# A change to a kernel

A Trainium2 kernel in Tile for eight cores. Each change is traced through the code before it is run; then its result is given, and at the end why.

## The inputs

From the reference program:

~~~python
D_MODEL = 1024
BATCH = 1
SEQ = 512
DEPTH = 1
D_PLE = 256
D_MIX = 2 * D_MODEL
GM_WIDTH = D_MIX // 2
GM_HEADS = 8
GM_HEAD_DIM = GM_WIDTH // GM_HEADS
GM_CHUNK = 128
SSD_WIDTH = D_MIX - GM_WIDTH
SSD_HEAD_DIM = 64
SSD_HEADS = SSD_WIDTH // SSD_HEAD_DIM
SSD_GROUPS = 2
SSD_HEADS_PER_GROUP = SSD_HEADS // SSD_GROUPS
SSD_STATE = 128
SSD_CONV = 4
SSD_CHUNK = 128
D_FF = 4 * D_MODEL
EPS = 1e-6
GM_COLS = 2 * GM_WIDTH
SSD_CONV_CH = SSD_WIDTH + 2 * SSD_GROUPS * SSD_STATE
SSD_COLS = SSD_WIDTH + SSD_CONV_CH + SSD_HEADS
D_IN_PROJ = GM_COLS + SSD_COLS
kernel_name = "hybrid_gmlp_ssd_parallel_heads"
_drawn_inputs = setup_float32
def setup_float32(seed: int = 0) -> dict:
    key = jax.random.key(0)
    ks = jax.random.split(key, 24)
    f32 = jnp.float32
    nrm = lambda k, shape, scale: jax.random.normal(k, shape, f32) * scale
    gain = lambda k, shape: 1.0 + 0.05 * jax.random.normal(k, shape, f32)
    dt_init = jnp.exp(jax.random.uniform(ks[14], (DEPTH, SSD_HEADS), f32,
                                         np.log(1e-3).astype(np.float32), np.log(1e-1).astype(np.float32)))
    return {
        "x": jax.random.normal(ks[0], (BATCH, SEQ, D_MODEL), f32),
        "p": jax.random.normal(ks[1], (DEPTH, BATCH, SEQ, D_PLE), f32),
        "norm_mix_g": gain(ks[2], (DEPTH, D_MODEL)),
        "w_in": nrm(ks[3], (DEPTH, D_MODEL, D_IN_PROJ), D_MODEL ** -0.5),
        "gm_v_norm_g": gain(ks[4], (DEPTH, GM_WIDTH)),
        "gm_ws": nrm(ks[5], (DEPTH, GM_HEADS, GM_CHUNK, GM_CHUNK), GM_CHUNK ** -0.5),
        "gm_bs": gain(ks[6], (DEPTH, GM_HEADS, GM_CHUNK)),
        "gm_out_norm_g": gain(ks[7], (DEPTH, GM_WIDTH)),
        "ssd_conv_w": nrm(ks[8], (DEPTH, SSD_CONV, SSD_CONV_CH), SSD_CONV ** -0.5),
        "ssd_conv_b": nrm(ks[9], (DEPTH, SSD_CONV_CH), 0.02),
        "ssd_dt_bias": dt_init + jnp.log(-jnp.expm1(-dt_init)),
        "ssd_a_log": jnp.log(jax.random.uniform(ks[10], (DEPTH, SSD_HEADS), f32, 1.0, 16.0)),
        "ssd_d": gain(ks[11], (DEPTH, SSD_HEADS)),
        "ssd_norm_g": gain(ks[12], (DEPTH, SSD_WIDTH)),
        "w_out": nrm(ks[13], (DEPTH, D_MIX, D_MODEL), D_MIX ** -0.5),
        "norm_mlp_g": gain(ks[15], (DEPTH, D_MODEL)),
        "w_ff1": nrm(ks[16], (DEPTH, D_MODEL, D_FF), D_MODEL ** -0.5),
        "w_ff2": nrm(ks[17], (DEPTH, D_FF, D_MODEL), D_FF ** -0.5),
        "ple_norm_g": gain(ks[18], (DEPTH, D_MODEL)),
        "w_ple_gate": nrm(ks[19], (DEPTH, D_MODEL, D_MODEL), D_MODEL ** -0.5),
        "w_ple_proj": nrm(ks[20], (DEPTH, D_PLE, D_MODEL), D_PLE ** -0.5),
        "final_norm_g": gain(ks[21], (D_MODEL,)),
    }
def setup_float32(seed=0):
    import zlib
    import numpy as np
    out = dict(_drawn_inputs(seed))
    spreads = {}
    factors = {'gm_v_norm_g': 4.006, 'ssd_conv_b': 3.87, 'ple_norm_g': 25.791, 'gm_bs': 5.083}
    for name, (base, spread) in spreads.items():
        noise = np.random.default_rng([zlib.crc32(name.encode()), seed]).standard_normal(out[name].shape)
        drawn = base * np.exp(spread * noise) if base else spread * noise
        out[name] = __import__('jax').numpy.asarray(drawn.astype(out[name].dtype))
    for name, factor in factors.items():
        out[name] = (out[name] * factor).astype(out[name].dtype)
    return out
def setup_inputs():
    return {k: jnp.asarray(v).astype(jnp.bfloat16) for k, v in setup_float32(0).items()}
~~~

## The kernel

This version passes the check below. Parts that the changes do not touch are left out, as marked.

~~~python
import concourse.bass as bass
import concourse.tile as tile
from concourse import mybir
ALL = ("core_a", "core_b", "hbm")
BF = mybir.dt.bfloat16
F32 = mybir.dt.float32
AF = mybir.ActivationFunctionType
OP = mybir.AluOpType
EPS = 1e-6
SEGS = [(0, 256), (256, 256)]
PIECES = [[(0, 2), (2, 2)], [(0, 2), (2, 1), (3, 1)]]
def input_shard_spec():
# ... lines 13 to 26 left out
def kernel(tc, ins, outs):
    nc = tc.nc
    out = outs[0]
    V, S, G, T, Y = nc.vector, nc.scalar, nc.gpsimd, nc.tensor, nc.sync
    from contextlib import ExitStack
    ctx = ExitStack()
    with ctx:
        W = ctx.enter_context(tc.sbuf_pool(name="w", bufs=1))
        D = ctx.enter_context(tc.sbuf_pool(name="d", bufs=2))
        PS = ctx.enter_context(tc.psum_pool(name="ps", bufs=1))
        def psum(name, long=False):
            return PS.tile([128, 512], F32, name=name, tag="pa" if long else "ps", bufs=3 if long else 5)
# ... lines 39 to 56 left out
        grp_v = V.partition_id() // 4
# ... lines 58 to 61 left out
        def bc(ap, shape):
            return ap.to_broadcast(shape)
        ident = W.tile([128, 128], BF, name="ident")
        V.memset(ident[:], 0.0)
        G.affine_select(out=ident[:], in_=ident[:], compare_op=OP.not_equal, fill=1.0, base=0,
                        pattern=[[-1, 128]], channel_multiplier=1)
        ones = W.tile([128, 256], BF, name="ones")
        V.memset(ones[:], 1.0)
        epst = W.tile([128, 1], F32, name="epst")
        V.memset(epst[:], EPS)
        onec = W.tile([128, 1], F32, name="onec")
        V.memset(onec[:], 1.0)
        c256 = W.tile([128, 1], BF, name="c256")
# ... lines 75 to 80 stand in the diff
        wk = {k: W.tile([128, 8, 128], BF, name=f"w{k}", tag=f"w{k}") for k in ("u", "z", "x")}
        wbc = W.tile([128, 8, 2, 32], BF, name="wbc")
        cst = W.tile([128, 128], BF, name="cst")
        gmr = W.tile([8, 128], BF, name="gmr")
        V.memset(cst[:], 0.0)
        def row(ap):
            return ap.rearrange("o (r c) -> (o r) c", c=128)
        S.dma_start(out=gmr[:], in_=row(ins["norm_mix_g"][:, :]))
        for c in range(4):
            Y.dma_start(out=xt[c][:], in_=x_d[c * 128 : c * 128 + 128, :])
        hd = W.tile([128, 2, 2], BF, name="hd")
        S.preload_act_table_set("natural_log_exp_and_others")
        pid = Y.partition_id()
        grp = pid // 4
        Y.dma_start(out=wv[:, :, 0:128], in_=w_in[:, :, bass.ds(pid * 128 + 1024, 128)])
        Y.dma_start(out=wv[:, :, 128:130], in_=w_in[:, :, bass.ds(pid * 2 + 4608, 2)])
        cw, cb = ins["ssd_conv_w"][0], ins["ssd_conv_b"]
        for j in range(2):
            Y.dma_start(out=wbc[:, :, j, :], in_=w_in[:, :, bass.ds(pid * 32 + 4096 + 256 * j, 32)])
        for j, (o, off) in enumerate(((pid, 0), (grp, 1024), (grp, 1280))):
# ... lines 101 to 107 stand in the diff
        ws = W.tile([128, 128], BF, name="ws")
        bsr = W.tile([128, 128], BF, name="bsr")
        V.memset(bsr[:], 0.0)
        G.dma_start(out=hd[:, 0, :], in_=ins["ssd_dt_bias"][0].partition_broadcast(128))
        G.dma_start(out=hd[:, 1, :], in_=ins["ssd_a_log"][0].partition_broadcast(128))
        G.dma_start(out=cst[8:9, :], in_=ins["gm_out_norm_g"][:, :])
        G.dma_start(out=cst[9:10, :], in_=ins["ssd_norm_g"][:, :])
        G.dma_start(out=cst[24:32, :], in_=row(ins["ple_norm_g"][:, :]))
        G.dma_start(out=cst[47:48, :], in_=ins["norm_mlp_g"][:, :])
# ... lines 117 to 121 left out
        pre = W.tile([128, 3, 515], BF, name="pre")
# ... lines 123 to 130 left out
        V.memset(pre[:, :, 0:3], 0.0)
        def selectors():
            V.reduce_sum(q32[:], ident[:].rearrange("p (a n) -> p n a", n=32), axis=mybir.AxisListType.X)
            V.tensor_scalar(Q[:], bc(q32[:].unsqueeze(1), [128, 4, 32]), 1.0 / 1024, None, OP.mult)
            V.reduce_sum(e16[:], ident[:].rearrange("p (r t) -> p t r", t=16), axis=mybir.AxisListType.X)
            for j in range(2):
                V.tensor_copy(E[:, j, 16 * j : 16 * j + 16], e16[:])
        state = W.tile([128, 128], F32, name="state")
        prevp = [W.tile([128, 2, 128], BF, name=f"prevp{c}") for c in range(4)]
        xdtp = [W.tile([128, 2, 2, 128], BF, name=f"xdtp{i}") for i in range(NS)]
        for t in prevp[1:] + xdtp:
            V.memset(t[:], 0.0)
        xo = W.tile([128, 4, 128], BF, name="xo")
# ... lines 144 to 156 stand in the diff
        pt = [W.tile([32, 256], BF, name=f"pt{i}") for i in range(NS)]
        gfin = W.tile([128, 256], BF, name="gfin")
        def after(dma, ins_):
            tc.add_manual_dep(dma.ins, ins_.ins.name,
                              mybir.DependencyInfo(mybir.DependencyClass.Sync, mybir.DependencyReason.DATA),
                              reason="keep the DMA queues free for the exchange")
        w2d = ins["w_ff2"][0].rearrange("(c p) n -> p c n", p=128)
        def load_w2(j, on):
            after(Y.dma_start(out=w2[:, 2 * j : 2 * j + 2, :], in_=w2d[:, 2 * j : 2 * j + 2, :]), on)
        def load_pt():
            for i, (t0, n) in enumerate(SEGS):
                pd = ins["p"][0, 0][t0 : t0 + n, :].rearrange("(n r) d -> n (r d)", r=8)
                Y.dma_start(out=pt[i][:], in_=pd[:, bass.ds(pid * 256, 256)])
        wgd = ins["w_ple_gate"][0].rearrange("(c p) n -> p c n", p=128)
        def load_wp(on):
            after(Y.dma_start(out=wp[:], in_=ins["w_ple_proj"][0].rearrange("(c p) n -> p c n", p=128)), on)
        def load_wg(j, on):
            if j < 2:
                for k in (2 * j, 2 * j + 1):
                    wg[k] = W.tile([128, 1024], BF, name=f"wg{k}", tag=f"xw{k}")
                    after(Y.dma_start(out=wg[k][:], in_=wgd[:, k, :]), on)
            else:
                t = W.tile([128, 2, 1024], BF, name=f"wgp{j}")
                wg[2 * j], wg[2 * j + 1] = t[:, 0, :], t[:, 1, :]
                after(Y.dma_start(out=t[:], in_=wgd[:, 2 * j : 2 * j + 2, :]), on)
        def load_gfin():
            for q in range(4):
                Y.dma_start(
                    out=gfin[32 * q : 32 * q + 32, :],
                    in_=ins["final_norm_g"][256 * q : 256 * q + 256].partition_broadcast(32),
                )
        wup = psum("wup")
# ... lines 189 to 191 left out
        cps = psum("cps")
        T.matmul(cps[:, 0:8], lhsT=gmr[:], rhs=ident[0:8, 0:8], start=True, stop=True)
        gmix = W.tile([128, 8], F32, name="gmix")
        V.tensor_copy(gmix[:], cps[:, 0:8])
        xT = W.tile([128, 8, 512], BF, name="xT")
        xtp = {}
        def warm(ps, n, o=0):
# ... lines 199 to 201 left out
        rs = W.tile([128, 4], F32, name="rs")
# ... lines 203 to 209 left out
        def x_rs():
            S.activation(rs[:], ss[:], AF.Ln, bias=epst[:], scale=1.0 / 1024)
            S.activation(rs[:], rs[:], AF.Exp, scale=-0.5)
        dg = W.tile([128, 4, 128], BF, name="dg")
        def x_diag():
            G.tensor_tensor(dg[:], bc(ident[:].unsqueeze(1), [128, 4, 128]), bc(rs[:].unsqueeze(2), [128, 4, 128]), OP.mult)
        def x_row():
            rp = psum("rrp")
            T.matmul(rp[:], lhsT=ones[:, 0:128], rhs=dg[:].rearrange("p c t -> p (c t)"), start=True, stop=True)
            R["rrp"] = rp
        def x_rowc():
            S.copy(rrow[:], R["rrp"][:])
        def x_turn(c, w=0):
            for hf in range(2):
                tp = xtp[c, hf] = psum("xtp", hf == 1)
                if hf == 0:
                    warm(tp, w)
                for k in range(4):
                    kc = hf * 4 + k
                    T.matmul(tp[:, k * 128 : k * 128 + 128], lhsT=xt[c][:, kc * 128 : kc * 128 + 128],
                             rhs=ident[:], start=True, stop=True)
        def x_evac(c, hf, on_act):
            tp = xtp[c, hf]
            if not on_act:
                V.tensor_tensor(xT[:, hf * 4 : hf * 4 + 4, c * 128 : c * 128 + 128],
                                tp[:].rearrange("p (k t) -> p k t", k=4),
                                bc(gmix[:, 4 * hf : 4 * hf + 4].unsqueeze(2), [128, 4, 128]), OP.mult)
            else:
                for k in range(4 * hf, 4 * hf + 4):
                    S.activation(xT[:, k, c * 128 : c * 128 + 128], tp[:, (k % 4) * 128 : (k % 4) * 128 + 128],
                                 AF.Copy, scale=gmix[:, k : k + 1])
        colf = W.tile([128, 48], F32, name="colf")
        goa, gob, gple, gmlp = colf[:, 8:9], colf[:, 9:10], colf[:, 24:32], colf[:, 47:48]
        colh = W.tile([128, 15], F32, name="colh")
        gobh = W.tile([128, 1], F32, name="gobh")
        sel = W.tile([128, 3], BF, name="sel")
        mT = W.tile([128, 128], BF, name="mT")
        diag = W.tile([128, 3, 4, 128], BF, name="diag")
# ... lines 248 to 258 stand in the diff
        def prepare_a():
            R["wps"] = psum("wps")
            T.matmul(R["wps"][:, 0:128], lhsT=ws[:], rhs=ident[:], start=True, stop=True)
        def prepare_b():
            wps = R["wps"]
            V.tensor_scalar(gobh[:], gob, 0.5, None, OP.mult)
            V.tensor_scalar(sel[:], ident[:, 36:47:5], 0.5, None, OP.mult)
            V.tensor_tensor(mT[:], wps[:, 0:128], U[:], OP.mult)
            dcf = W.tile([128, 1], F32, name="dcf")
            V.tensor_copy(dcf[:], dch[:])
            V.tensor_scalar(dd[:], ident[:], dcf[:], None, OP.mult)
        R = {}
# ... lines 271 to 275 left out
        def proj_v(i, w=0):
            t0, n = SEGS[i]
            vps = psum("vps", True)
            warm(vps, w)
            for c in range(2):
                for k in range(8):
                    T.matmul(vps[:, c * 256 : c * 256 + 130],
                             lhsT=xT[:, k, t0 + c * 128 : t0 + c * 128 + 128], rhs=wv[:, k, :],
                             start=k == 0, stop=k == 7)
            v3 = vps[:].rearrange("p (c f) -> p c f", c=2)
            return v3
        def dt_raw(i, v3):
            for c in range(2):
                V.scalar_tensor_tensor(dtr[:, 2 * i + c, :], v3[:, c, 128:130], rs[:, 2 * i + c : 2 * i + c + 1], hd[:, 0, :],
                                       OP.mult, OP.add)
        def decay_rates():
            S.activation(At[:], hd[:, 1, :], AF.Exp)
            V.tensor_scalar(At[:], At[:], -1.0, None, OP.mult)
        def steps_a(i):
# ... lines 295 to 298 left out
            S.activation(ab[:], ab[:], AF.Exp)
            S.activation(ab[:], ab[:], AF.Ln, bias=onec[:])
            R["sab", i] = ab
        def steps_b(i):
            hs = slice(2 * i, 2 * i + 2)
            d8, ab = dtr[:, hs, :], R["sab", i]
            V.scalar_tensor_tensor(dt[:, hs, :], d8, 0.0, ab[:], OP.max, OP.add)
            Ab = bc(At[:].unsqueeze(1), [128, 2, 2])
            hi = dhi[:, 4 * i : 4 * i + 4].rearrange("p (c h) -> p c h", h=2)
            V.tensor_tensor(hi, dt[:, hs, :], Ab, OP.mult)
            V.tensor_tensor(dA[:, hs, :], dt[:, hs, :], Ab, OP.mult)
            V.tensor_tensor(dlob[:, 4 * i : 4 * i + 4].rearrange("p (c h) -> p c h", h=2), dA[:, hs, :], hi, OP.subtract)
        def proj_bc():
            bp = psum("bcp")
            for c in range(4):
# ... lines 314 to 319 stand in the diff
            bcast(bcr, bs[:], repeat="R p f -> S p R f")
        def bc_turn(j):
# ... lines 322 to 339 stand in the diff
                T.matmul(ps[:, t0 : t0 + n], lhsT=wk["u"][:, kc, :], rhs=xT[:, kc, t0 : t0 + n], start=kc == 0, stop=kc == 7)
        un = D.tile([128, 512], F32, name="un", tag="k2a")
        def norm_u(ps, i):
            t0, n = SEGS[i]
            V.tensor_tensor(un[:, t0 : t0 + n], ps[:, t0 : t0 + n], rrow[:, t0 : t0 + n], OP.mult)
        def gelu_u(i):
            t0, n = SEGS[i]
            S.activation(gu[:, t0 : t0 + n], un[:, t0 : t0 + n], AF.Gelu)
        def Pm(k, i, ks=range(8)):
            t0, n = SEGS[i]
            if ks[0] == 0:
                R["pp", k, i] = psum("pps", k == "z")
            for kc in ks:
                T.matmul(R["pp", k, i][:, 0:n], lhsT=wk[k][:, kc, :], rhs=xT[:, kc, t0 : t0 + n], start=kc == 0, stop=kc == 7)
        def Pe(k, i):
            t0, n = SEGS[i]
            if k == "z":
                R["zn", i] = D.tile([128, n], F32, name="zn", tag="k1b")
                dst = R["zn", i][:]
            else:
                dst = pre[:, "xbc".index(k), 3 + t0 : 3 + t0 + n]
            V.tensor_tensor(dst, R["pp", k, i][:, 0:n], rrow[:, t0 : t0 + n], OP.mult)
        def P(k, i):
            Pm(k, i)
            Pe(k, i)
        def silu_z(i):
            n = SEGS[i][1]
            zs = D.tile([128, n], BF, name="zs")
            if i == 0:
                th = D.tile([128, n], BF, name="zth", tag="cth1")
                S.activation(th[:], R["zn", i][:], AF.Tanh, scale=0.5)
                V.scalar_tensor_tensor(zs[:], th[:], 1.0, R["zn", i][:], OP.add, OP.mult)
            else:
                S.activation(zs[:], R["zn", i][:], AF.Silu)
            R["zs", i] = zs
        def Cvm(k, i):
            t0, n = SEGS[i]
            j = "xbc".index(k)
            cp = R["cp", k, i] = psum("cvp")
            for tap in range(4):
                T.matmul(cp[:, 0:n], lhsT=diag[:, j, tap, :], rhs=pre[:, j, t0 + tap : t0 + tap + n],
                         start=tap == 0, stop=tap == 3 and i > 0)
            a = R[k, i] = D.tile([128, n], BF, name=f"a{k}")
            if i == 0:
                T.matmul(cp[:, 0:n], lhsT=cst[:], rhs=bc(sel[:, j : j + 1], [128, n]), start=False, stop=True)
                th = R["th", k] = D.tile([128, n], BF, name="cth", tag=f"cth{j % 2}")
                S.activation(th[:], cp[:, 0:n], AF.Tanh)
            else:
                S.activation(a[:], cp[:, 0:n], AF.Silu, bias=colf[:, 36 + 5 * j : 37 + 5 * j], scale=2.0)
        def Cve(k):
            cp = R["cp", k, 0]
            V.scalar_tensor_tensor(R[k, 0][:], R["th", k][:], 1.0, cp[:, 0 : SEGS[0][1]], OP.add, OP.mult)
        def Cv(k, i):
            Cvm(k, i)
            if i == 0:
                Cve(k)
        def unscaled(i, nm):
            p, g = R["yp" + nm, i]
            yu = R["yu" + nm, i] = D.tile([128, 256], BF, name="yu" + nm)
            V.tensor_tensor(yu[:], p, g, OP.mult)
        def stats_sq(i, nm):
            sq = R["sq" + nm, i] = D.tile([128, 256], BF, name="sq" + nm)
            S.activation(sq[:], R["yu" + nm, i][:], AF.Square, scale=0.5 if i == 0 and nm == "b" else 1.0)
        def stats(i, nm):
            sq = R["sq" + nm, i]
            sp = psum("sp" + nm, True)
            for c in range(2):
                T.matmul(sp[:, c : c + 1], lhsT=sq[:, c * 128 : c * 128 + 128], rhs=ones[:, 0:1], start=True, stop=True)
            so = D.tile([128, 2], F32, name="so" + nm)
            op = V.tensor_scalar(so[:], sp[:, 0:2], 1.0 / 1024 if nm == "a" else 1.0 / 512, None, OP.mult)
            bcast((stA if nm == "a" else stB)[i], so[:], repeat="R p f -> S p R f")
            return op
        gvg = W.tile([128, 4, 128], BF, name="gvg")
        def vsum(i):
            sv = R["sv", i] = D.tile([128, 2], F32, name="sv")
            for c in range(2):
                gv = R["gv", i][:, c, :]
                jv = D.tile([128, 128], BF, name="jv")
                V.tensor_tensor_reduce(jv[:], gv, gv, 1.0 / 128, EPS, OP.mult, OP.add, sv[:, c : c + 1])
        def vgain(i):
            G.tensor_tensor(gvg[:, 2 * i : 2 * i + 2, :], R["gv", i][:], bc(gvrow[:].unsqueeze(1), [128, 2, 128]), OP.mult)
        def vpow(i):
            G.tensor_tensor(R["sv", i][:], R["sv", i][:], mhalf[:, 0:2], OP.pow)
        def vscale(i):
            vn = D.tile([128, 2, 128], BF, name="vn")
            G.tensor_tensor(vn[:], gvg[:, 2 * i : 2 * i + 2, :], bc(R["sv", i][:].unsqueeze(2), [128, 2, 128]), OP.mult)
            R["vn", i] = vn
        def mix(i):
            t0, n = SEGS[i]
            vn = R["vn", i]
            mp = psum("mp", True)
            for c in range(2):
                o = mp[:, c * 128 : c * 128 + 128]
                T.matmul(o, lhsT=vn[:, c, :], rhs=mT[:], start=True, stop=False)
                T.matmul(o, lhsT=ones[:, 0:128], rhs=bsr[:], start=False, stop=True)
            R["mp", i] = mp
        def mix_out(i):
# ... lines 437 to 443 stand in the diff
            o4 = slice(4 * i, 4 * i + 4)
            ncp = psum("ncp")
            T.matmul(ncp[:, 0:4], lhsT=U[:], rhs=dhi[:, o4], start=True, stop=False)
            T.matmul(ncp[:, 0:4], lhsT=U[:], rhs=dlob[:, o4], start=False, stop=True)
            ncs = D.tile([128, 4], F32, name="ncs")
            V.tensor_copy(ncs[:], ncp[:, 0:4])
            R["ncs", i], c1 = ncs, psum("c1")
            R["c1", i] = c1
            for a in range(4):
                o = c1[:, a * 128 : a * 128 + 128]
                T.matmul(o, lhsT=bc(dhi[:, 4 * i + a : 4 * i + a + 1], [128, 128]), rhs=U[:], start=True, stop=False)
                T.matmul(o, lhsT=bc(dlob[:, 4 * i + a : 4 * i + a + 1], [128, 128]), rhs=U[:], start=False, stop=True)
        def decays_b(i):
# ... lines 457 to 473 stand in the diff
            for c in range(2):
                cs = slice(c * 128, c * 128 + 128)
                if k == "x":
                    T.matmul(p[:, cs], lhsT=ax[:, cs], rhs=ident[:], start=True, stop=True)
                elif k == "b":
                    T.matmul(p[:, cs], lhsT=ab[:, cs], rhs=ident[:], start=True, stop=True)
                else:
# ... lines 481 to 490 stand in the diff
                            bc(dt[:, 2 * i : 2 * i + 2, :].unsqueeze(3), [128, 2, 2, 64]), OP.mult)
        def turn_d(i):
            Lm = R["dec", i][0]
            xdd = R["xdd", i] = D.tile([128, 2, 128], BF, name="xdd")
            V.tensor_tensor(xdd[:].rearrange("p c (h f) -> p c h f", h=2), R["xp", i], bc(Lm[:, :, :, 127:128], [128, 2, 2, 64]), OP.mult)
        def scan_s(i):
            Bt, xdd = R["Bt", i], R["xdd", i]
            sp = R["sp", i] = psum("ssp", True)
            for c in range(2):
# ... lines 500 to 506 stand in the diff
            lo = 1 if i == 0 else 0
            eng.tensor_tensor(Cs[:, lo:2], ec[:, lo:2],
                              bc(ac[:, lo * 128 : 256].rearrange("p (c l) -> p c l", l=128).unsqueeze(2), [128, 2 - lo, 2, 128]), OP.mult)
        def carry(i, c):
            gc = SEGS[i][0] // 128 + c
            sp, ecl = R["sp", i], R["dec", i][2]
            if gc == 0:
                V.tensor_copy(state[:], sp[:, 0:128])
            else:
                for h in range(2):
                    hs = slice(h * 64, h * 64 + 64)
                    V.scalar_tensor_tensor(state[:, hs], state[:, hs], ecl[:, 2 * c + h : 2 * c + h + 1],
                                           sp[:, c * 128 + h * 64 : c * 128 + h * 64 + 64], OP.mult, OP.add)
            V.tensor_copy(prevp[gc + 1][:].rearrange("p h (g f) -> p (h g) f", g=2)[:, 0::3, :],
                          state[:].rearrange("p (h f) -> p h f", h=2))
        def yout(i):
            t0, n = SEGS[i]
            M, Cs = R["M", i], R["Cs", i]
            xp = xdtp[i]
            yp = psum("yp", True)
            T.matmul(yp[:, 0:n], lhsT=dd[:], rhs=R["x", i][:], start=True, stop=False)
            for c in range(2):
                for h in range(2):
                    T.matmul(yp[:, c * 128 : c * 128 + 128], lhsT=xp[:, c, h, :], rhs=M[:, c, h, :], start=False, stop=False)
            for c in range(2):
                gc = t0 // 128 + c
                if gc > 0:
                    for h in range(2):
                        T.matmul(yp[:, c * 128 : c * 128 + 128], lhsT=prevp[gc][:, h, :], rhs=Cs[:, c, h, :], start=False,
                                 stop=c == 1 and h == 1)
            yb = D.tile([128, n], BF, name="yb")
            R["ypb", i] = yp[:, 0:n], R["zs", i][:]
            op = V.scalar_tensor_tensor(yb[:], yp[:, 0:n], gobh[:] if i == 0 else gob, R["zs", i][:], OP.mult, OP.mult)
            bcast(ygB[i], yb[:], repeat="R p f -> S p R f")
            R["yb", i, "op"] = op
        def rstd(i, nm):
# ... lines 543 to 550 left out
            G.tensor_tensor(rr[:], rr[:], mhalf[:, 0 : 2 if nm == "a" else 4], OP.pow)
# ... lines 552 to 560 left out
        def out_a(i, cs=range(2)):
            if cs[0] == 0:
                R["poa", i] = psum("poa")
            po = R["poa", i]
            for c in cs:
                for r in range(8):
                    T.matmul(po[:, c * 128 : c * 128 + 128], lhsT=ygA[i][:, r, c * 128 : c * 128 + 128], rhs=wo[:, r, :],
                             start=r == 0, stop=r == 7)
        def out_b(i):
            po = R["pob", i] = psum("pob")
            for g in range(2):
                for c in range(2):
                    o = 256 * g + 128 * c
                    for r in range(4 * g, 4 * g + 4):
                        T.matmul(po[:, o : o + 128], lhsT=ygB[i][:, r, c * 128 : c * 128 + 128], rhs=wo[:, 8 + r, :],
                                 start=r == 4 * g, stop=r == 4 * g + 3)
        def out_sum(i, nm, first):
            po, r = R["po" + nm, i], R["r" + nm, i]
            for g in range(1 if nm == "a" else 2):
                last = not first and (g == 1 or nm == "a")
                for c in range(2):
                    src = xo[:, SEGS[i][0] // 128 + c, :] if first and g == 0 else R["h", i][:, c, :]
# ... lines 583 to 589 left out
        def h_send(i):
            n = SEGS[i][1]
            hb = R["hb", i]
            htp = psum("htp", True)
            for c in range(2):
                T.matmul(htp[:, c * 128 : c * 128 + 128], lhsT=hb[:, c, :], rhs=ident[:], start=True, stop=True)
            hs = D.tile([128, n], BF, name="hs")
            R["hsop", i] = S.activation(hs[:], htp[:, 0:n], AF.Copy, scale=gmlp)
            bcast(hg[i], hs[:], repeat="R p f -> S p R f")
            bcast(hr[i], hb[:], rearrange="R (t S) j c -> S (j t) R c", sizes={"t": 16})
        def ff1m(i, f):
            t0, n = SEGS[i]
            if f == 0:
                R["hid", i] = D.tile([128, 4, n], BF, name="hid"), D.tile([128, 4, n], BF, name="rl", tag="k2a")
            ps = R["f1", i, f] = psum("f1p")
            for k in range(8):
                T.matmul(ps[:, 0:n], lhsT=w1[:, k, f * 128 : f * 128 + 128], rhs=hg[i][:, k, :], start=k == 0, stop=k == 7)
# ... lines 607 to 614 left out
        def ff2m(i, pc, j):
# ... lines 616 to 620 left out
            ps = psum("f2p")
# ... lines 622 to 625 left out
        def ff2e(i, pc, j):
# ... lines 627 to 632 left out
            else:
                R["pc"] = S.copy(dst, src)
# ... lines 635 to 639 left out
        def fa1(i):
            rps = psum("rps", True)
            for q in range(4):
                T.matmul(rps[32 * q : 32 * q + 32, 0:256], lhsT=ident[0:32, 0:32],
                         rhs=hr[i][:, 2 * q : 2 * q + 2, :].rearrange("p r c -> p (r c)"),
                         start=True, stop=True, tile_position=(0, 32 * q))
            ptp = psum("ptp", True)
            for e in range(2):
                T.matmul(ptp[:, e * 32 : e * 32 + 32], lhsT=pt[i][:, e * 128 : e * 128 + 128], rhs=ident[0:32, 0:32],
                         start=True, stop=True)
            res = D.tile([128, 256], F32, name="res")
            V.tensor_copy(res[:], rps[:, 0:256])
# ... lines 652 to 655 left out
            S.activation(jk[:], res[:], AF.Square, accum_out=ss[:])
            R["res", i], R["pT", i], R["ss", i] = res, pT, ss
        def fa2(i):
            pT, ss = R["pT", i], R["ss", i]
            qp = psum("qp0", True)
            T.matmul(qp[:, 0:1], lhsT=Qm, rhs=ss[:], start=True, stop=True)
            ppp = psum("ppp", True)
# ... lines 663 to 673 left out
        def fb1m(i, pcs):
            if pcs[0] == 0:
                R["fps", i] = psum("fps", True)
# ... lines 677 to 682 left out
        def fb1h(i):
            fps = R["fps", i]
            res, r2 = R["res", i], R["r2", i]
            h2 = D.tile([128, 256], BF, name="h2")
            V.scalar_tensor_tensor(h2[:], fps[:, 0:256], r2[:], res[:], OP.mult, OP.add)
# ... lines 688 to 691 left out
        def ft1(i):
            ms = R["ms", i]
            d2 = W.tile([32, 2, 32], BF, name="d2")
            V.tensor_scalar(d2[:, 0, :], ident[0:32, 0:32], ms[0:32, :], None, OP.mult)
            V.scalar_tensor_tensor(d2[:, 1, :], ident[0:32, 0:32], ms[0:32, :], d2[:, 0, :], OP.mult, OP.subtract)
# ... lines 697 to 701 left out
        def ft2(i, pc):
            q0, nq = PIECES[i][pc]
            ftp = R["ftp", pc] = psum("ftp")
# ... lines 705 to 708 left out
        def ft3(i, pc):
# ... lines 710 to 719 left out
            V.tensor_tensor(R["hTg"][:, ks, :], u, bc(gple[:, ks].unsqueeze(2), [128, 2 * nq, 32]), OP.mult)
        def ft4q(i, pc):
            q0, nq = PIECES[i][pc]
            if pc == 0:
                R["gps", i], R["qp1"] = psum("gps", True), psum("qp1", True)
# ... lines 725 to 733 left out
        def ft5(i):
            rg = D.tile([128, 1], F32, name="rg")
            V.tensor_scalar(rg[:], R["qp1"][:, 0:1], R["em"][:], None, OP.add)
            G.tensor_tensor(rg[:], rg[:], mhalf[:, 0:1], OP.pow)
# ... lines 738 to 742 left out
        def fb2(i, w=0):
            h2 = R["h2", i]
            tps = psum("htp", True)
            warm(tps, w, 256)
            for e in range(2):
                T.matmul(tps[:, e * 128 : e * 128 + 128], lhsT=h2[:, e * 128 : e * 128 + 128], rhs=ident[:],
                         start=True, stop=True)
            hT = D.tile([128, 2, 4, 32], BF, name="hT")
            V.tensor_tensor(hT[:], tps[:, 0:256].rearrange("p (e q n) -> p e q n", e=2, q=4),
                            bc(gple.rearrange("p (q e) -> p e q", e=2).unsqueeze(3), [128, 2, 4, 32]), OP.mult)
# ... lines 753 to 756 left out
        def fb2b(i):
            h2 = R["h2", i]
            hT, ss = R["hT", i]
            qp = psum("qp1", True)
# ... lines 761 to 763 left out
            G.tensor_tensor(rg[:], rg[:], mhalf[:, 0:1], OP.pow)
# ... lines 765 to 767 left out
        def fb3(i, w=0):
            hT = R["hT", i][0]
            gps = R["gps", i] = psum("gps", True)
# ... lines 771 to 777 left out
        def fb3b(i):
# ... lines 779 to 781 left out
            S.activation(th[:], gps[:, 0:256], AF.Tanh, scale=rg[:])
# ... lines 783 to 791 left out
        def fb4(i):
            t0, n = SEGS[i]
            hf, ss = R["h3", i]
            qp = psum("qp2", True)
# ... lines 796 to 800 left out
            else:
                V.tensor_scalar(rf[:], qp[:, 0:1], EPS, None, OP.add)
                G.tensor_tensor(rf[:], rf[:], mhalf[:, 0:1], OP.pow)
# ... lines 804 to 809 left out
        def send_out(i):
            t0, n = SEGS[i]
            ob = R["ob", i]
            for j in range(2):
                bcast(og[i][j], ob[64 * j : 64 * j + 64, :], repeat="R (q n) f -> S n R q f", sizes={"q": 2})
                Y.dma_start(out=out[0, t0 : t0 + n, 512 * j : 512 * j + 512].rearrange("(n r) f -> n r f", r=8),
# ... lines 816 to 828 left out
        x_evac(2, 0, False)
        x_evac(2, 1, False)
        x_turn(3, 3)
        x_sq(3, True)
        x_evac(3, 0, False)
        x_rs()
        x_evac(3, 1, True)
# ... lines 836 to 937 stand in the diff
        turn_b(1)
        h_send(0)
        load_w2(1, R["hsop", 0])
        Pm("z", 1)
        turn_p(1, "c")
        turn_c(1)
        turn_x(1)
        turn_d(1)
        unscaled(1, "a")
        stats_sq(1, "a")
        out_a(1, range(1))
        scan_s(1)
        scan_m(1)
        Pe("z", 1)
        carry(1, 0)
        silu_z(1)
        out_a(1, range(1, 2))
        yout(1)
        stats(1, "a")
        unscaled(1, "b")
        ff1(0, 0)
        stats_sq(1, "b")
        S.preload_act_table_set("sqrt_and_others")
        ff1m(0, 1)
        load_wg(0, stats(1, "b"))
# ... lines 963 to 966 left out
        out_b(1)
# ... lines 968 to 977 left out
        S.preload_act_table_set("silu_and_others")
# ... lines 979 to 1023 left out
        S.preload_act_table_set("sqrt_and_others")
# ... lines 1025 to 1027 left out
~~~

## The check

Each version is built for the chip and then run in the instruction-level simulator with its race detector on. The run must end, and the outputs must be finite and agree with the reference within bounds. A version can fail by a data race, a semaphore race, a deadlock, NaN or inf, wrong values, a read of memory that it has not written, or a refusal by the build. The simulator fills memory that was never written with NaN and refuses most reads of bytes that still belong to an earlier tile. Tile gives a tile its slot at its first write; tiles of one tag take their slots in the order in which the code first writes them, while other ready work may be reordered; a deadlock over slots is found when the kernel is built.

## Change 1, to the kernel above

~~~diff
--- before.py
+++ after.py
@@ -75,6 +75,8 @@
         V.memset(c256[:], 1.0 / 256)
         mhalf = W.tile([128, 8], F32, name="mhalf")
         V.memset(mhalf[:], -0.5)
+        own0 = W.tile([128, 4], F32, name="own0")
+        V.tensor_copy(own0[:], mhalf[:, bass.ds(grp_v * 4, 4)])
         x_d, w_in = ins["x"][0], ins["w_in"][0].rearrange("(c p) n -> p c n", p=128)
         xt = [W.tile([128, 1024], BF, name=f"x{c}", tag=f"xw{c}") for c in range(4)]
         wv = W.tile([128, 8, 130], BF, name="wv")
@@ -101,7 +103,7 @@
             Y.dma_start(out=cst[32 + 5 * j : 36 + 5 * j, :], in_=cw[:, bass.ds(o * 128 + off, 128)])
             Y.dma_start(out=cst[36 + 5 * j : 37 + 5 * j, :], in_=cb[:, bass.ds(o * 128 + off, 128)])
         wo = W.tile([128, 16, 128], BF, name="wo")
-        for k, off in (("x", 3072), ("u", 0)):
+        for k, off in (("x", 3072),):
             Y.dma_start(out=wk[k][:], in_=w_in[:, :, bass.ds(pid * 128 + off, 128)])
         gvrow = W.tile([128, 128], BF, name="gvrow")
         dch = W.tile([128, 1], BF, name="dch")
@@ -144,13 +146,15 @@
         w1 = W.tile([128, 8, 512], BF, name="w1")
         w1d = ins["w_ff1"][0].rearrange("(c p) n -> p c n", p=128)
         def load_early(on):
-            after(Y.dma_start(out=wk["z"][:], in_=w_in[:, :, bass.ds(pid * 128 + 2048, 128)]), on)
+            for k, off in (("z", 2048), ("u", 0)):
+                after(Y.dma_start(out=wk[k][:], in_=w_in[:, :, bass.ds(pid * 128 + off, 128)]), on)
             after(Y.dma_start(out=wo[:], in_=ins["w_out"][0].rearrange("(c p) n -> p c n", p=128)), on)
-            after(Y.dma_start(
-                out=xo[:], in_=x_d.rearrange("(c p) n -> p c n", p=128)[:, :, bass.ds(pid * 128, 128)]
-            ), on)
-            for j in range(2):
-                after(Y.dma_start(out=w1[:, 4 * j : 4 * j + 4, :], in_=w1d[:, 4 * j : 4 * j + 4, :]), on)
+        def load_w1(j, on):
+            if j == 0:
+                after(Y.dma_start(
+                    out=xo[:], in_=x_d.rearrange("(c p) n -> p c n", p=128)[:, :, bass.ds(pid * 128, 128)]
+                ), on)
+            after(Y.dma_start(out=w1[:, 4 * j : 4 * j + 4, :], in_=w1d[:, 4 * j : 4 * j + 4, :]), on)
         w2 = W.tile([128, 4, 1024], BF, name="w2")
         wg = {}
         wp = W.tile([128, 2, 1024], BF, name="wp")
@@ -248,11 +252,12 @@
         dd = W.tile([128, 128], BF, name="dd")
         At = W.tile([128, 2], F32, name="At")
         def prepare():
-            cps = psum("cps")
-            T.matmul(cps[:, 0:48], lhsT=cst[0:48, :], rhs=ident[0:48, 0:48], start=True, stop=True)
+            cps = R["cps"]
             V.tensor_copy(colf[:], cps[:, 0:48])
             V.tensor_scalar(colh[:], colf[:, 32:47], 0.5, None, OP.mult)
-            make_diag(0)
+        def prepare_c():
+            R["cps"] = psum("cps")
+            T.matmul(R["cps"][:, 0:48], lhsT=cst[0:48, :], rhs=ident[0:48, 0:48], start=True, stop=True)
         def make_diag(j):
             G.tensor_tensor(diag[:, j], bc(ident[:].unsqueeze(1), [128, 4, 128]),
                             bc(colh[:, 5 * j : 5 * j + 4].unsqueeze(2), [128, 4, 128]), OP.mult)
@@ -314,6 +319,9 @@
                 for k in range(8):
                     T.matmul(bp[:, c * 64 : c * 64 + 64], lhsT=xT[:, k, c * 128 : c * 128 + 128],
                              rhs=wbc[:, k].rearrange("p j n -> p (j n)"), start=k == 0, stop=k == 7)
+            R["bcp"] = bp
+        def send_bc():
+            bp = R["bcp"]
             bs = W.tile([128, 256], BF, name="bcs")
             R["bs"] = V.tensor_tensor(bs[:].rearrange("p (c n) -> p c n", c=4), bp[:, 0:256].rearrange("p (c n) -> p c n", c=4),
                             bc(rs[:].unsqueeze(2), [128, 4, 64]), OP.mult)
@@ -322,18 +330,19 @@
             own = W.tile([128, 4, 128], BF, name=f"bco{j}")
             V.tensor_copy(own[:].rearrange("p c (m n) -> p c m n", m=4),
                           bcr[:, bass.ds(grp_v * 4, 4), :].rearrange("p m (c j n) -> p c j m n", c=4, j=2)[:, :, j])
-            p = R["bct", j] = psum("bct")
+            p = R["bct", j] = psum("bct", True)
             for c in range(4):
                 T.matmul(p[:, c * 128 : c * 128 + 128], lhsT=own[:, c, :], rhs=ident[:], start=True, stop=True)
         def bc_evac(j, i):
             t0, n = SEGS[i]
-            V.tensor_copy(pre[:, 1 + j, 3 + t0 : 3 + t0 + n], R["bct", j][:, t0 : t0 + n])
+            (V.tensor_copy if j == 0 else S.copy)(pre[:, 1 + j, 3 + t0 : 3 + t0 + n], R["bct", j][:, t0 : t0 + n])
         gu = W.tile([128, 512], BF, name="gu")
-        def gelu_v(i, v3):
-            gv = D.tile([128, 2, 128], BF, name="gv")
-            for c in range(2):
-                S.activation(gv[:, c, :], v3[:, c, 0:128], AF.Gelu, scale=rs[:, 2 * i + c : 2 * i + c + 1])
-            R["gv", i] = gv
+        def evac_v(i, v3):
+            ve = R["ve", i] = D.tile([128, 2, 128], F32, name="ve", tag="res")
+            V.tensor_tensor(ve[:], v3[:, :, 0:128], bc(rs[:, 2 * i : 2 * i + 2].unsqueeze(2), [128, 2, 128]), OP.mult)
+        def gelu_v(i):
+            gv = R["gv", i] = D.tile([128, 2, 128], BF, name="gv")
+            S.activation(gv[:], R["ve", i][:], AF.Gelu)
         def proj_u(ps, i, ks):
             t0, n = SEGS[i]
             for kc in ks:
@@ -437,7 +446,7 @@
             t0, n = SEGS[i]
             ya = D.tile([128, n], BF, name="ya")
             R["ypa", i] = R["mp", i][:, 0:n], gu[:, t0 : t0 + n]
-            V.scalar_tensor_tensor(ya[:], R["mp", i][:, 0:n], goa, gu[:, t0 : t0 + n], OP.mult, OP.mult)
+            R["ya", i, "op"] = V.scalar_tensor_tensor(ya[:], R["mp", i][:, 0:n], goa, gu[:, t0 : t0 + n], OP.mult, OP.mult)
             bcast(ygA[i], ya[:], repeat="R p f -> S p R f")
             R["ya", i] = ya
         def decays(i):
@@ -457,17 +466,22 @@
             ncs, c1 = R["ncs", i], R["c1", i]
             sgf = D.tile([128, 4, 128], F32, name="sgf", tag="k2b")
             V.tensor_tensor(sgf[:], c1[:].rearrange("p (a l) -> p a l", a=4), bc(ncs[:].unsqueeze(2), [128, 4, 128]), OP.subtract)
+            R["sgf", i] = sgf
+        def decays_m(i):
+            sgf = R["sgf", i]
             G.affine_select(out=sgf[:], in_=sgf[:], compare_op=OP.is_ge, fill=-1e4, base=0,
                             pattern=[[0, 4], [1, 128]], channel_multiplier=-1)
+        def decays_e(i):
+            c1 = R["c1", i]
             ec = D.tile([128, 2, 2, 128], BF, name="ec")
             lo = 1 if i == 0 else 0
             S.activation(ec[:, lo:2].rearrange("p c h l -> p (c h l)"), c1[:, lo * 256 : 512], AF.Exp)
             ecl = D.tile([128, 4], F32, name="ecl")
             S.activation(ecl[:], c1[:].rearrange("p (a l) -> p a l", a=4)[:, :, 127], AF.Exp)
-            R["dec", i] = D.tile([128, 2, 2, 128], BF, name="Lm"), ec, ecl, sgf
+            R["dec", i] = D.tile([128, 2, 2, 128], BF, name="Lm"), ec, ecl
         def lexp(i):
-            Lm, ec, ecl, sgf = R["dec", i]
-            S.activation(Lm[:].rearrange("p c h l -> p (c h l)"), sgf[:].rearrange("p a l -> p (a l)"), AF.Exp)
+            Lm = R["dec", i][0]
+            S.activation(Lm[:].rearrange("p c h l -> p (c h l)"), R["sgf", i][:].rearrange("p a l -> p (a l)"), AF.Exp)
         def turn_p(i, k):
             ax, ab, ac = R["x", i], R["b", i], R["c", i]
             p = R["t" + k, i] = psum("t" + k)
@@ -481,10 +495,14 @@
                     T.matmul(p[:, cs], lhsT=ab[:, cs], rhs=ac[:, cs], start=True, stop=True)
         def turn_b(i):
             Bt = R["Bt", i] = D.tile([128, 2, 128], BF, name="Bt")
-            S.copy(Bt[:].rearrange("p c l -> p (c l)"), R["tb", i][:, 0:256])
+            (V.tensor_copy if i == 0 else S.copy)(Bt[:].rearrange("p c l -> p (c l)"), R["tb", i][:, 0:256])
         def turn_c(i):
-            cbm = R["cbm", i] = D.tile([128, 2, 128], BF, name="cbm")
+            if i == 0:
+                R["cbm", i] = R["tc", i][:, 0:256].rearrange("p (c l) -> p c l", c=2)
+                return
+            cbm = D.tile([128, 2, 128], BF, name="cbm")
             S.copy(cbm[:].rearrange("p c l -> p (c l)"), R["tc", i][:, 0:256])
+            R["cbm", i] = cbm[:]
         def turn_x(i):
             xp = R["xp", i] = xdtp[i][:].rearrange("p c h (g f) -> p c (h g) f", g=2)[:, :, 0::3, :]
             V.tensor_tensor(xp, R["tx", i][:, 0:256].rearrange("p (c h f) -> p c h f", c=2, h=2),
@@ -500,7 +518,7 @@
                 T.matmul(sp[:, c * 128 : c * 128 + 128], lhsT=Bt[:, c, :], rhs=xdd[:, c, :], start=True, stop=True)
         def scan_m(i):
             M = R["M", i] = D.tile([128, 2, 2, 128], BF, name="M")
-            V.tensor_tensor(M[:], R["dec", i][0][:], bc(R["cbm", i][:].unsqueeze(2), [128, 2, 2, 128]), OP.mult)
+            V.tensor_tensor(M[:], R["dec", i][0][:], bc(R["cbm", i].unsqueeze(2), [128, 2, 2, 128]), OP.mult)
         def cscale(i, eng):
             ec, ac = R["dec", i][1], R["c", i]
             Cs = R["Cs", i] = D.tile([128, 2, 2, 128], BF, name="Cs")
@@ -836,102 +854,116 @@
         decay_rates()
         x_diag()
         v0 = proj_v(0, 3)
+        proj_bc()
+        prepare_c()
+        x_row()
         v1 = proj_v(1)
+        evac_v(0, v0)
         dt_raw(0, v0)
         steps_a(0)
+        send_bc()
+        load_early(R["bs"])
+        prepare()
+        make_diag(0)
+        x_rowc()
+        steps_b(0)
         dt_raw(1, v1)
         steps_a(1)
-        prepare()
-        x_row()
+        decays(0)
         prepare_a()
-        steps_b(0)
-        x_rowc()
+        make_diag(1)
+        S.preload_act_table_set("exp_and_others")
+        evac_v(1, v1)
         steps_b(1)
-        proj_bc()
-        load_early(R["bs"])
-        make_diag(1)
-        decays(0)
         decays_b(0)
+        decays_m(0)
+        decays(1)
+        prepare_b()
+        decays_e(0)
+        Pm("x", 0)
+        decays_b(1)
+        make_diag(2)
         lexp(0)
-        make_diag(2)
-        prepare_b()
-        S.preload_act_table_set("gelu_and_others")
-        P("x", 0)
-        up = psum("ups", True)
-        proj_u(up, 0, range(8))
-        norm_u(up, 0)
-        Cvm("x", 0)
         bc_turn(0)
         bc_turn(1)
+        Pe("x", 0)
+        decays_m(1)
+        decays_e(1)
         bc_evac(0, 0)
         bc_evac(1, 0)
+        Cvm("x", 0)
         bc_evac(0, 1)
         bc_evac(1, 1)
+        Cvm("b", 0)
         Cve("x")
-        gelu_v(0, v0)
-        vsum(0)
-        vgain(0)
-        vpow(0)
-        vscale(0)
-        proj_u(up, 1, range(4))
-        Cv("b", 0)
+        lexp(1)
         Cvm("c", 0)
+        Cve("b")
+        S.preload_act_table_set("gelu_and_others")
         turn_p(0, "x")
+        Pm("z", 0, range(4))
         turn_x(0)
         Cve("c")
+        turn_p(0, "b")
+        Pm("z", 0, range(4, 8))
+        turn_b(0)
         turn_d(0)
-        gelu_u(0)
-        gelu_v(1, v1)
-        proj_u(up, 1, range(4, 8))
-        turn_p(0, "b")
-        turn_b(0)
+        Pe("z", 0)
         turn_p(0, "c")
         turn_c(0)
-        norm_u(up, 1)
         cscale(0, G)
-        Pm("z", 0, range(4))
+        gelu_v(0)
+        up = psum("ups", True)
+        proj_u(up, 0, range(4))
         scan_s(0)
         scan_m(0)
-        Pm("z", 0, range(4, 8))
+        proj_u(up, 0, range(4, 8))
         carry(0, 0)
+        vgain(0)
+        vsum(0)
+        vpow(0)
+        silu_z(0)
+        norm_u(up, 0)
+        gelu_u(0)
+        gelu_v(1)
+        proj_u(up, 1, range(4))
+        yout(0)
+        proj_u(up, 1, range(4, 8))
+        norm_u(up, 1)
+        gelu_u(1)
+        vscale(0)
+        Pm("x", 1)
+        unscaled(0, "b")
+        stats_sq(0, "b")
+        carry(0, 1)
         mix(0)
-        Pe("z", 0)
         mix_out(0)
-        silu_z(0)
-        gelu_u(1)
-        S.preload_act_table_set("exp_and_others")
-        yout(0)
-        decays(1)
-        unscaled(0, "b")
-        unscaled(0, "a")
-        stats_sq(0, "b")
-        stats_sq(0, "a")
-        decays_b(1)
-        lexp(1)
-        S.preload_act_table_set("silu_and_others")
-        P("x", 1)
-        out_a(0, range(1))
-        stats(0, "b")
-        so = stats(0, "a")
-        load_w2(0, so)
-        load_pt()
-        load_gfin()
-        out_a(0, range(1, 2))
+        so = stats(0, "b")
+        load_w1(0, so)
+        Pe("x", 1)
         vsum(1)
         vgain(1)
         vpow(1)
+        unscaled(0, "a")
+        stats_sq(0, "a")
+        S.preload_act_table_set("silu_and_others")
+        Cv("b", 1)
+        so = stats(0, "a")
         vscale(1)
-        carry(0, 1)
-        Cv("b", 1)
+        load_w1(1, so)
+        load_pt()
+        load_gfin()
         rstd(0, "b")
+        out_b(0)
+        Cv("x", 1)
+        Cv("c", 1)
         rstd(0, "a")
         mix(1)
         mix_out(1)
-        out_b(0)
-        Cv("x", 1)
         out_sum(0, "b", True)
+        load_w2(0, R["ya", 1, "op"])
+        out_a(0)
         out_sum(0, "a", False)
-        Cv("c", 1)
         cscale(1, G)
         turn_p(1, "x")
         turn_p(1, "b")
~~~

### Trace

1. Hunks in order.
 - `own0` is a new [128,4] F32 tile, written by a VectorE copy of `mhalf` at a register offset.
 - The `wk["u"]` load moves into `load_early`.
 - `xo` and `w1` move from `load_early` to `load_w1(j, on)`.
 - `prepare` is split: `prepare_c` does the matmul into a "ps" tile, and `make_diag(0)` is called separately.
 - `proj_bc` is split, with `send_bc` doing the scaling and the bcast.
 - `bct` moves from tag "ps" (5) to "pa" (3), and its j=1 evacuation moves to ScalarE.
 - `evac_v` writes a new F32 tile `ve` with tag "res"; `gelu_v` now reads `ve`.
 - `mix_out` records its op.
 - `decays_b` is split into `decays_b`, `decays_m` and `decays_e`; `R["dec"]` becomes a triple.
 - `turn_b(0)` goes to VectorE. `turn_c(0)` keeps `cbm` as a PSUM view, and `scan_m` reads it.
 - The main sequence is reordered.

2. Does `own0` read out of bounds or unwritten bytes? `V.memset(mhalf[:], -0.5)` stands just above it. `grp_v = V.partition_id() // 4` is 0 or 1 on eight cores, so `bass.ds(grp_v * 4, 4)` covers columns 0..3 or 4..7 of 8. `bc_turn` uses the same expression on `bcr`. Nothing printed reads `own0`, and it holds only 16 bytes per partition. Harmless.

3. Names set before they are read.
 - `send_bc` reads `R["bcp"]`, set by `proj_bc()` earlier; it sets `R["bs"]`, and `load_early(R["bs"])` comes next.
 - `prepare` reads `R["cps"]`, set by `prepare_c()`.
 - `load_w2(0, R["ya", 1, "op"])` follows `mix_out(1)`.
 - `load_w1(0, so)` takes the op returned by `stats(0, "b")`.
 - `R["sgf", i]` is set in `decays_b`, ahead of `decays_m` and `lexp`.
 - `turn_d` takes index 0 of `R["dec"]`, `cscale` index 1 and `carry` index 2, so the triple serves all three.
 
 No key is read too early.

4. Moved loads. `wk["z"]` and `wk["u"]` are written by `load_early`, ahead of `Pm("z", 0, ...)` and `proj_u`. `xo` is written in `load_w1(0)`, before `out_sum(0, "b", True)` reads it. Both halves of `w1` are issued before `ff1(0, 0)`. Can an added `after` edge close a cycle? `stats(0, "b")` needs `yout(0)`, whose inputs, among them `wk`, the conv output and `bcr`, are all issued earlier. `ya` of segment 1 needs `mp`, `gu` and `goa`; none needs `w2`. The edges point backwards in program order.

5. Do the "pa" tiles fit three slots in first-write order?
 - `v0`, `v1`: two live. `v0` ends at `dt_raw(0, v0)` after `evac_v(0, v0)`; `v1` ends at `evac_v(1, v1)`.
 - `bct` 0 and 1: two live, until `bc_evac(0, 1)` and `bc_evac(1, 1)`.
 - z of segment 0: one, freed by `Pe("z", 0)`.
 - `ups` 1, `ssp` 2, `yp` 3. Does anything ask for a fourth? The next is `mp` in `mix(0)`. Before it stand `norm_u(up, 1)`, `unscaled(0, "b")` and `carry(0, 1)`, which end all three tiles.
 - `mp` 1, `spb` 2, and `spb` ends inside `stats`. `unscaled(0, "a")` ends `mp`, then `spa`.
 - `mp` of segment 1, then `htp` and z: three at most. `unscaled(1, "a")` precedes `scan_s(1)`.
 
 The tightest point is exactly three.

6. The "ps" tiles, five slots.
 - `bcp`, `cps`, `rrp`: three. They end at `send_bc`, `prepare` and `x_rowc`.
 - `decays(0)`: `ncp` ends at its copy; `c1` of segment 0 stays live. `prepare_a` adds `wps`. `decays(1)` adds `ncp`, then `c1`: three live together.
 - `prepare_b` ends `wps`, `decays_e(0)` ends the first `c1`, `Pm("x", 0)` adds one, `decays_e(1)` ends the second `c1`.
 - Conv tiles: x and b live (two), `Cve("x")`, c added (two), then `Cve("b")`; `tx` makes two. `tb` and `tc` follow, `tc` living to `scan_m(0)`.
 - Later `pob` stays live across two `cvp` tiles, then `poa` comes.
 
 Any tile in an unprinted line of `rstd` cannot be counted, but the printed load leaves room.

7. Is PSUM `cbm` legal and complete in `scan_m(0)`? `turn_p(0, "c")` fills columns 0..127 and 128..255 of the tile, and the view takes `[:, 0:256]`. The VectorE multiply has `Lm` in SBUF and one PSUM input; the Trainium skill's PSUM page allows at most one PSUM tensor input there. The output `M` is in SBUF. For segment 1, `R["cbm", i] = cbm[:]` gives an AP too, so `.unsqueeze(2)` works on both. Tile sees the read of `tc` and holds its slot.

8. Engine choice elsewhere. `evac_v` reads PSUM `v3` and SBUF `rs` on VectorE and writes F32 SBUF. `S.copy` of `bct` 1 reads PSUM on ScalarE. `decays_m` runs on GpSimd with `sgf` in SBUF, and `vgain`, `vscale` and `cscale(0, G)` also touch SBUF only. No GpSimd operand is in PSUM.

9. SBUF tags with two slots.
 - "res": `ve` 0 and 1 are 1024 bytes each, the size of `res` [128,256] F32. Both are written before either GELU, which fills two slots; `gelu_v(0)` and `gelu_v(1)` end them well before `fa1`.
 - "k2b": `sgf` 0 and 1, read by `lexp(0)` and `lexp(1)`.
 - "Lm", "ec", "ecl", "ncs": two tiles each over the whole kernel.
 - "cth0": x and c; "cth1": b and `zth`.
 
 Each fits without a third claimant in the printed lines.

10. Is anything consumed before its value exists?
 - `x_rowc` precedes `Pe("x", 0)`.
 - `make_diag(0)`, `(1)` and `(2)` precede `Cvm("x", 0)`, and so precede every conv.
 - `prepare_b` writes `sel`, `gobh`, `mT` and `dd` before `Cvm`, `mix` and `yout`.
 - `steps_b(0)` precedes `decays(0)`; `steps_b(1)` precedes `decays(1)`.
 - `carry(0, 0)` writes `prevp[1]` before `yout(0)`; `carry(0, 1)` writes `prevp[2]` before `yout(1)`.
 - `bc_evac(j, 0)` fills `pre` columns 3..258, and the last tap of segment 0 reads up to 258; columns 0..2 are memset.
 - `vscale(0)` precedes `mix(0)`, `gelu_u(0)` precedes `mix_out(0)`, and `silu_z(0)` precedes `yout(0)`.
 
 Nothing is inverted.

11. Accumulation in `up`. `proj_u(up, 0, range(4))` and `(4, 8)` finish the first 256 columns before `proj_u(up, 1, range(4))` starts with `start=kc == 0`. That start clears written-bits over the bank, not data, by the skill's PSUM page; the first group is complete, so no partial sum is lost. Other matmuls in between write other tiles.

12. Values. GELU of `rs*v`, formerly a scale operand, is now taken from an F32 product: the same quantity. `cbm` in F32 for segment 0 loses less than bf16 did. `out_sum(0, "b", True)` still precedes the `"a"` call with its operands ready.

13. Exchange across cores. Sends of `ygB[0]`, `ygA[0]`, `stB[0]` and `stA[0]` stand before `rstd(0, "b")`, `out_b(0)` and `out_a(0)` in the common program, so no core waits on data that a peer sends only after a matching wait. The body of `bcast` is left out.

14. Weighing. No printed line gives a fault. The riskiest new access is `scan_m(0)` reading the PSUM `tc` tile, closed by its one-PSUM-operand form and the tile staying live through that read. Next is the three-slot "pa" peak at `yout(0)`, closed by `carry(0, 1)` and `unscaled(0, "b")` before `mix(0)`. The forecast is a pass, with residual doubt over unprinted lines.

Verdict before the run: it passes the check (chance of passing: 87 in 100).

### Result

The version passed the check.

## Why change 1 passed

A near version deadlocked:

~~~text
concourse.bass_interp.DeadlockException: Deadlock detected!
Tile spb_672 (needed by I-673, InstMatmult from kernel.py::416) is waiting for a slot of tag 'pa' of pool 'ps' (bufs=3); all of that tag's slots are held by mp_663, ssp_602, ups_597.
If the tiles on a line above must be live at the same time, raise bufs= for their tag or give some of them another tag.
Core 0, ins I-674, InstMatmult from kernel.py::416 deadlocked waiting for instruction I-673, InstMatmult from kernel.py::416 to start in instruction I-674
Core 0, ins I-676, InstTensorScalarPtr from kernel.py::418 deadlocked waiting for instruction I-674, InstMatmult from kernel.py::416 to complete in instruction I-676
[cut]
~~~

From that version to this one:

~~~diff
--- before.py
+++ after.py
@@ -930,14 +930,15 @@
         yout(0)
         proj_u(up, 1, range(4, 8))
+        norm_u(up, 1)
+        gelu_u(1)
         vscale(0)
         Pm("x", 1)
         unscaled(0, "b")
         stats_sq(0, "b")
+        carry(0, 1)
         mix(0)
         mix_out(0)
         so = stats(0, "b")
         load_w1(0, so)
-        norm_u(up, 1)
-        gelu_u(1)
         Pe("x", 1)
         vsum(1)
@@ -953,5 +954,4 @@
         load_pt()
         load_gfin()
-        carry(0, 1)
         rstd(0, "b")
         out_b(0)
~~~

The tightest place is tag `pa`, where `psum` gives long tiles three slots. At `yout(0)` the tiles `ups`, `ssp` and `yp` hold all three. `mix(0)` then needs one for `mp`, and `stats(0, "b")` another for `spb`.

In this version `norm_u(up, 1)` ends `ups`, `unscaled(0, "b")` makes the last read of `yp`, and `carry(0, 1)` makes the last read of `ssp`, all before `mix(0)`. So `mp` takes one slot and `spb` a second.

The near version had `norm_u(up, 1)` after `stats(0, "b")` and `carry(0, 1)` after `load_gfin()`. There `unscaled(0, "b")` freed only `yp`, and `mp` took that slot. The message says `spb_672` waits while `mp_663`, `ssp_602` and `ups_597` hold the slots. The reads that would free them, `unscaled(0, "a")`, `carry(0, 1)` and `norm_u(up, 1)`, are VectorE work written after the `stats` operation that needs `spb`. Likely they queued behind I-676, which waits for I-674, which waits for I-673. The three-slot limit is in the code; the holders come from the message. Moving only one of the two reads was not run.

The trace in hindsight. Step 5 decided it: it counted `ups`, `ssp`, `yp` and named the three operations that end them before `mix(0)`, as the near version's message bears out. Step 14 set this place second, behind the PSUM read in `scan_m(0)`.

Step 9 is false in "Each fits without a third claimant in the printed lines": `fa1` prints `res = D.tile([128, 256], F32, name="res")`, so tag "res" has claimants beyond the two `ve` tiles. The step itself mentions `fa1`, and both GELU reads are written earlier.

Steps 6 and 13 leaned on left-out lines (`rstd`, `bcast`). The pass settles the slot counts, at the build, and, for the simulator, the PSUM `cbm` read; it settles nothing about how the kernel runs on the chip.

To carry over. When a reordering leaves a tag at its slot limit, list the live tiles at each new first write and check that enough of their last reads are written before it, rather than behind an operation on the same engine that needs the new tile.
